# A change to a kernel

A Trainium2 kernel in Tile. Each change is traced through the code before it is run; then its result is given, and at the end why.

## The inputs

From the reference program:

~~~python
D_MODEL = 1024
BATCH = 1
SEQ = 512
DEPTH = 1
A_HEADS = 8
A_HEAD_DIM = 64
IDX_HEADS = 8
IDX_DIM = 64
TOPK_MAX = 256
Q_BLOCK = 128
ROPE_THETA = 10000.0
B_HEADS = 4
B_KEY_DIM = 128
B_VAL_DIM = 128
CONV_WIDTH = 4
CHUNK = 64
D_FF = 2816
MACARON_WEIGHT = 0.5
DEEPNORM_ALPHA = (2.0 * DEPTH) ** 0.25
DEEPNORM_BETA = (8.0 * DEPTH) ** -0.25
LN_EPS = 1e-5
RMS_EPS = 1e-6
N_MOD = 9
MIX_WIDTH = A_HEADS * A_HEAD_DIM + B_HEADS * B_VAL_DIM
IN_SPLITS = (A_HEADS * A_HEAD_DIM, A_HEAD_DIM, A_HEAD_DIM,
             IDX_HEADS * IDX_DIM, IDX_DIM, IDX_HEADS,
             B_HEADS * B_KEY_DIM, B_HEADS * B_KEY_DIM, B_HEADS * B_VAL_DIM,
             B_HEADS * B_VAL_DIM, B_HEADS, B_HEADS)
IN_WIDTH = sum(IN_SPLITS)
CONV_CH = 2 * B_HEADS * B_KEY_DIM + B_HEADS * B_VAL_DIM
kernel_name = "hymba_dsa_gdn_macaron_deepnorm_adaln"
~~~

The reference program's inputs, by name, type and shape:

~~~text
x: float32 [1, 512, 1024]
c: float32 [1, 1024]
positions: int32 [1, 512]
w_ada: float32 [1, 1024, 9216]
b_ada: float32 [1, 9216]
ffn1_w1: float32 [1, 1024, 2816]
ffn1_w3: float32 [1, 1024, 2816]
ffn1_w2: float32 [1, 2816, 1024]
ln1_g: float32 [1, 1024]
ln1_b: float32 [1, 1024]
w_in: float32 [1, 1024, 3280]
conv_w: float32 [1, 4, 1536]
a_log: float32 [1, 4]
dt_bias: float32 [1, 4]
dn_norm_g: float32 [1, 128]
w_out: float32 [1, 1024, 1024]
ln2_g: float32 [1, 1024]
ln2_b: float32 [1, 1024]
ffn2_w1: float32 [1, 1024, 2816]
ffn2_w3: float32 [1, 1024, 2816]
ffn2_w2: float32 [1, 2816, 1024]
ln3_g: float32 [1, 1024]
ln3_b: float32 [1, 1024]
~~~

## The kernel

This version passes the check below. Parts that the changes do not touch are left out, as marked.

~~~python
import heapq
import math
from contextlib import ExitStack
import numpy as np
import concourse.bass as bass
import concourse.tile as tile
from concourse import mybir
from concourse._compat import with_exitstack
F32 = mybir.dt.float32
F32R = mybir.dt.float32r
I32 = mybir.dt.int32
AF = mybir.ActivationFunctionType
ALU = mybir.AluOpType
P = 128
T = 512
D = 1024
KD = D // P
DFF = 2816
NF = DFF // P
G0 = 3
NBIG, NW, NRAW = 70, 4, 5
ALPHA = 2.0 ** 0.25
LN_EPS = 1e-5
RMS_EPS = 1e-6
NEG = -1.0e30
GONE = -3.0e38
PI = 3.1415925
SH1, SC1, G1, SH2, SC2, G2, SH3, SC3, G3 = range(9)
ADA_ORDER = (G1, SH2, SC2, G2, SH3, SC3, G3)
PAR = {}
# ... lines 31 to 35 left out
NPAR = _n
CST = {}
# ... lines 38 to 41 left out
NCST = _n
# ... lines 43 to 45 left out
    def put(name, a):
        c[:, CST[name][0]:CST[name][1]] = a
# ... lines 48 to 57 left out
def cols(v):
    return np.asarray(v).reshape(-1, P).T
# ... lines 60 to 72 left out
    def put(name, a):
        par[:, PAR[name][0]:PAR[name][1]] = a
# ... lines 75 to 109 left out
class Tile_:
    def __init__(s, pool, shape, dtype, tag, name, limit):
        s.pool, s.shape, s.dtype, s.tag, s.name, s.limit = pool, tuple(shape), dtype, tag, name, limit
        s.real = None
        s.width = int(np.prod(shape[1:]))
        s.log = []
        s.ops = []
    def get(s):
        if s.real is None:
            s.real = s.pool.tile(list(s.shape), s.dtype, tag=s.tag, name=s.name)
        return s.real
    def view(s):
        dims, st = [], 1
        for n in reversed(s.shape):
            dims.append((st, n))
            st *= n
        return View(s, (), 0, dims[::-1], s.dtype)
class View:
    def __init__(s, tile_, chain, off, dims, dtype):
        s.tile, s.chain, s.off, s.dims, s.dtype = tile_, chain, off, dims, dtype
    shape = property(lambda s: tuple(n for _, n in s.dims))
    def _new(s, step, off=None, dims=None, dtype=None):
        return View(s.tile, s.chain + (step,), s.off if off is None else off,
                    s.dims if dims is None else dims, dtype or s.dtype)
# ... lines 134 to 146 left out
    def bitcast(s, dtype):
        return s._new(("bitcast", dtype), dtype=dtype)
    def unsqueeze(s, ax):
        return s._new(("unsqueeze", ax), dims=s.dims[:ax] + [(0, 1)] + s.dims[ax:])
    def broadcast_to(s, shape):
        dims = [(st if n == m else 0, m) for (st, n), m in zip(s.dims, shape)]
        return s._new(("broadcast_to", list(shape)), dims=dims)
    def rearrange(s, pattern, **kw):
        left, right = pattern.split("->")
        def parse(x):
            res, group = [], None
            for w in x.replace("(", " ( ").replace(")", " ) ").split():
                if w == "(":
                    group = []
                elif w == ")":
                    res.append(group)
                    group = None
                elif group is not None:
                    group.append(w)
                else:
                    res.append([w])
            return res
        names = {}
        for grp, (st, n) in zip(parse(left), s.dims):
            known = 1
            for w in grp:
                known *= kw.get(w, 1)
            sizes = [kw.get(w, n // known) if len(grp) > 1 else n for w in grp]
            for w, m in zip(reversed(grp), reversed(sizes)):
                names[w] = (st, m)
                st *= m
        dims = []
        for grp in parse(right):
            st, n = names[grp[-1]]
            for w in reversed(grp[:-1]):
                n *= names[w][1]
            dims.append((st, n))
        return s._new(("rearrange", pattern, kw), dims=dims)
    def box(s):
        w = s.tile.width
        p0, c0 = divmod(s.off, w)
        p1, c1 = p0, c0
# ... lines 189 to 197 left out
    def free(s):
        n = 1
        for _, m in s.dims[1:]:
            n *= m
        return n
    def real(s):
        a = s.tile.get()
        for step in s.chain:
            if step[0] == "get":
                a = a[step[1]]
            elif step[0] == "rearrange":
                a = a.rearrange(step[1], **step[2])
            else:
                a = getattr(a, step[0])(step[1])
        return a
# ... lines 213 to 216 left out
    def __init__(s, g, name):
        s.g, s.name = g, name
    def __getattr__(s, meth):
        return lambda *a, **k: s.g.add(s.name, meth, a, k)
SILU_SET, EXP_SET = 1, 2
class Graph:
    def __init__(s, tc):
        s.tc, s.nc = tc, tc.nc
        s.ops = []
        for n in ("vector", "scalar", "gpsimd", "tensor", "sync"):
            setattr(s, n, Engine(s, n))
        s.boost = 0
        s.pe, s.ahead = [], 130
        s.limits = {}
    def tile(s, pool, shape, dtype, tag, name, limit=None):
        t = Tile_(pool, shape, dtype, tag, name, limit)
        if limit:
            s.limits[tag] = limit
        return t.view()
    def ext(s, ap):
        t = Tile_(None, ap.shape, ap.dtype, None, "ext", None)
        t.real = ap
        return t.view()
    def add(s, eng, meth, a, k):
        o = Op()
        o.i, o.eng, o.meth, o.args, o.kw = len(s.ops), eng, meth, a, k
        vs = [x for x in a if isinstance(x, View)]
        outs = vs[:1]
        ins = vs[1:]
        if meth == "tensor_tensor_reduce":
            outs.append(ins.pop())
        for key, x in k.items():
            if isinstance(x, View):
                (outs if key == "accum_out" else ins).append(x)
        o.outs, o.ins = outs, ins
        deps = set()
        for v, wr in [(x, False) for x in ins] + [(x, True) for x in outs]:
            t = v.tile
            if t.pool is None:
                continue
            b = v.box()
            if t.tag == "p":
                b = (0, P - 1, 0, t.width - 1)
            keep = []
            for (oo, ob, ow) in t.log:
                over = ob[0] <= b[1] and b[0] <= ob[1] and ob[2] <= b[3] and b[2] <= ob[3]
                if over and (wr or ow) and oo is not o:
                    deps.add(oo)
                    if wr and b[0] <= ob[0] and ob[1] <= b[1] and b[2] <= ob[2] and ob[3] <= b[3]:
                        continue
                keep.append((oo, ob, ow))
            keep.append((o, b, wr))
            t.log = keep
            t.ops.append(o)
        deps.discard(o)
        if not deps and any(v.tile.tag == "t" for v in outs) and len(s.pe) > s.ahead:
            deps.add(s.pe[-s.ahead])
        if eng == "tensor":
            s.pe.append(o)
        o.deps = deps
        o.tiles = {v.tile for v in ins + outs if v.tile.pool is not None}
        s.price(o)
        o.prio = o.i - s.boost
        o.users = []
        s.ops.append(o)
        return o
    def price(s, o):
# ... lines 284 to 318 left out
        else:
# ... lines 320 to 325 left out
            o.cost = max(c, 0.07)
    def order(s):
        for o in s.ops:
            o.ndep, o.ready = len(o.deps), 0.0
# ... lines 330 to 349 left out
        done = [False] * len(s.ops)
# ... lines 351 to 433 left out
        s.makespan = max(o.end for o in s.ops)
        return res
    def emit(s, seq):
        real = lambda x: x.real() if isinstance(x, View) else x
        with s.tc.manual_schedule():
            for o in seq:
                getattr(getattr(s.nc, o.eng), o.meth)(*[real(x) for x in o.args],
                                                      **{k: real(v) for k, v in o.kw.items()})
class Build:
    def __init__(s, ctx, tc, d, out, dbg=None):
        s.g = s.nc = Graph(tc)
        s.d = {k: s.g.ext(v) for k, v in d.items()}
        s.out = s.g.ext(out)
        s.dbg = {k: s.g.ext(v) for k, v in (dbg or {}).items()}
        pool = lambda n, b, **k: ctx.enter_context(tc.tile_pool(name=n, bufs=b, **k))
        s.const = pool("const", 1)
        s.big = pool("big", NBIG)
        s.wr = pool("wr", NW)
        s.wraw = pool("wraw", NRAW)
        s.dram = pool("dram", 1, space=bass.MemoryType.DRAM)
        s.small = pool("small", 10)
        s.acc = pool("acc", 3)
        s.ps = pool("ps", 8, space=bass.MemoryType.PSUM)
        s.uid = 0
    def name(s, n):
        s.uid += 1
        return f"{n}_{s.uid}"
    def t(s, n="t", dt=F32):
        return s.g.tile(s.big, [P, T], dt, "t", s.name(n), NBIG)
    def bank(s, n="p"):
        return s.g.tile(s.ps, [P, T], F32, "p", s.name(n), 8)
    def sm(s, w, n="sm", tag=None, dt=F32):
        big = w > 64
        return s.g.tile(s.acc if big else s.small, [P, w], dt, tag or f"s{w}", s.name(n), 3 if big else 10)
    def keep(s, w, n, dt=F32):
        return s.g.tile(s.const, [P, w], dt, n, n)
    def c_(s, name):
        a, b = CST[name]
        return s.cst[:, a:b]
    def p_(s, name, i=None):
        a, b = PAR[name]
        return s.par[:, a:b] if i is None else s.par[:, a + i:a + i + 1]
    def split(s, src, n="x"):
        nc = s.nc
        hi, lo = s.t(n + "h", F32R), s.t(n + "l", F32R)
        nc.scalar.activation(hi, src, AF.Copy)
        nc.vector.tensor_sub(lo, src, hi.bitcast(F32))
        return hi, lo
    def wload(s, src, n):
        nc = s.nc
        raw = s.g.tile(s.wraw, [P, 1024], F32, "raw", s.name("raw"), NRAW)
        nc.sync.dma_start(raw[:, :n], src)
        return raw
    def weights(s, src, n):
        nc = s.nc
        raw = s.wload(src, n)
        hi = s.g.tile(s.wr, [P, 1024], F32R, "hi", s.name("hi"), NW)
        nc.scalar.activation(hi[:, :n], raw[:, :n], AF.Copy)
        lo = s.g.tile(s.wr, [P, 1024], F32R, "lo", s.name("lo"), NW)
        nc.vector.tensor_sub(lo[:, :n], raw[:, :n], hi[:, :n].bitcast(F32))
        return hi, lo
    def mm3(s, out, wh, wl, xh, xl, start, stop):
        mm = s.nc.tensor.matmul
        mm(out, wh, xh, start=start, stop=False)
        mm(out, wh, xl, start=False, stop=False)
        mm(out, wl, xh, start=False, stop=stop)
    def setup(s):
        nc = s.nc
        s.par = s.keep(NPAR, "par")
        s.cst = s.keep(NCST, "cst")
        nc.gpsimd.dma_start(s.par, s.d["par"])
        nc.gpsimd.dma_start(s.cst, s.d["cst"])
        s.sc = s.keep(8, "silu_c")
        nc.scalar.activation(s.sc, s.p_("c"), AF.Silu)
        s.mod = {}
    def ada(s, ch):
        nc = s.nc
        acc = s.sm(256, "acc")
        av = acc.rearrange("p (g c) -> p g c", g=2)
        for q in range(2):
            raw = s.wload(s.d["wada"][2 * ch + q], 1024).rearrange("p (g k c) -> p g k c", g=2, k=4)
            for k in range(4):
                col = s.sc[:, 4 * q + k:4 * q + k + 1]
                if q == k == 0:
                    nc.vector.tensor_scalar(av, raw[:, :, 0, :], col, None, op0=ALU.mult)
                else:
                    nc.vector.scalar_tensor_tensor(av, raw[:, :, k, :], col, av, op0=ALU.mult, op1=ALU.add)
        pp = s.bank("ada")
        for g in range(2):
            nc.tensor.matmul(pp[:, g:g + 1], acc[:, g * P:(g + 1) * P], s.c_("ones")[:, 0:1], start=True, stop=True)
        if ch < 8:
            m = s.keep(2, f"mod1_{ch}")
            nc.vector.tensor_add(m, pp[:, 0:2], s.p_("bada")[:, 2 * ch:2 * ch + 2])
            s.mod[SH1, ch], s.mod[SC1, ch] = m[:, 0:1], m[:, 1:2]
            nc.vector.tensor_scalar(m[:, 1:2], m[:, 1:2], 1.0, None, op0=ALU.add)
        else:
            v, q = ADA_ORDER[(ch - 8) // 4], (ch - 8) % 4
            if q == 0:
                s.mod[v] = s.keep(8, f"mod_{v}")
            nc.vector.tensor_add(s.mod[v][:, 2 * q:2 * q + 2], pp[:, 0:2], s.p_("bada")[:, 2 * ch:2 * ch + 2])
    def ada_some(s, n):
        for _ in range(n):
            if s.ada_next < 36:
                s.ada(s.ada_next)
                s.ada_next += 1
    def glu(s, p1, p3):
        nc = s.nc
        a = s.t("sil")
        nc.scalar.activation(a, p1, AF.Silu)
        nc.vector.tensor_mul(a, a, p3)
        return s.split(a, "h")
    def first_group(s, src, us, halves):
        banks = [s.bank("g") for _ in range(6)]
        skew = 3 if len(halves) > 1 else 0
        ws = {}
        def go(k, c0, c1):
            uh, ul = us(k)
            for b in range(6):
                wh, wl = ws[k](b)
                s.mm3(banks[b][:, c0:c1], wh, wl, uh[:, c0:c1], ul[:, c0:c1],
                      k == 0 and c0 == 0, k == KD - 1 and c1 == T)
        for k in range(KD + skew):
            if k < KD:
                us(k)
                if skew and k < 2:
                    ws[k] = s.weights_big(src[k])
                else:
                    ws[k] = s.weights_of(src[k])
                go(k, *halves[0])
            if skew and k >= skew:
                go(k - skew, *halves[1])
                del ws[k - skew]
        return banks
    def weights_of(s, src):
        wh, wl = s.weights(src, 768)
        return lambda b: (wh[:, b * P:(b + 1) * P], wl[:, b * P:(b + 1) * P])
    def weights_big(s, src):
        nc = s.nc
        ts = []
        for o, n in ((0, 512), (512, 256)):
            raw = s.t("wb")
            nc.sync.dma_start(raw[:, :n], src[:, o:o + n])
            hi, lo = s.t("wbh", F32R), s.t("wbl", F32R)
            nc.scalar.activation(hi[:, :n], raw[:, :n], AF.Copy)
            nc.vector.tensor_sub(lo[:, :n], raw[:, :n], hi[:, :n].bitcast(F32))
            ts.append((hi, lo))
        def get(b):
            hi, lo = ts[b // 4]
            o = (b % 4) * P
            return hi[:, o:o + P], lo[:, o:o + P]
        return get
    def ffn(s, n, us, halves, ada_plan, res):
        nc = s.nc
        hs = []
        banks = s.first_group(s.d[f"f{n}a"], us, halves)
        banks = [banks[2 * g:2 * g + 2] for g in range(G0)]
        for p1, p3 in banks:
            hs.append(s.glu(p1, p3))
        for f in range(NF - G0):
            p1, p3 = s.bank("p1"), s.bank("p3")
            for b, pb in enumerate((p1, p3)):
                wh, wl = s.weights(s.d[f"f{n}b"][2 * f + b], 1024)
                for k in range(KD):
                    uh, ul = us(k)
                    o = k * P
                    s.mm3(pb, wh[:, o:o + P], wl[:, o:o + P], uh, ul, k == 0, k == KD - 1)
            hs.append(s.glu(p1, p3))
            s.ada_some(ada_plan(f))
        for dt in range(KD):
            src = s.d[f"f{n}c"][dt]
            ws = [s.weights(src[:, q * 1024:min(q * 1024 + 1024, NF * P)], min(1024, NF * P - q * 1024)) for q in range(3)]
            for c0, c1 in halves_of(dt):
                y = s.bank("y")
                for f in range(NF):
                    wh, wl = ws[f // 8]
                    o = (f % 8) * P
                    s.mm3(y[:, c0:c1], wh[:, o:o + P], wl[:, o:o + P], hs[f][0][:, c0:c1], hs[f][1][:, c0:c1],
                          f == 0, f == NF - 1)
                res(dt, y, c0, c1)
            s.ada_some(ada_plan(100 + dt))
    def rsqrt(s, v, w, n=3):
        nc = s.nc
        y, t, nv = s.sm(w, "rs"), s.sm(w, "rs"), s.sm(w, "rs")
        yi = y.bitcast(I32)
        nc.vector.tensor_scalar(yi, v.bitcast(I32), 1, None, op0=ALU.logical_shift_right)
        nc.vector.tensor_scalar(yi, yi, -1, 0x5F3759DF, op0=ALU.mult, op1=ALU.add)
        nc.vector.tensor_scalar(nv, v, -0.5, None, op0=ALU.mult)
        for _ in range(n):
            nc.vector.tensor_mul(t, y, y)
            nc.vector.tensor_mul(t, t, nv)
            nc.vector.scalar_tensor_tensor(y, t, 1.5, y, op0=ALU.add, op1=ALU.mult)
        return y
    def ln_begin(s):
        s.s1, s.s2 = s.t("s1"), s.t("s2")
        s.rs = {}
    def ln_add(s, dt, r, c0, c1):
        nc = s.nc
        s.rs[dt] = r
        if dt == 0:
            nc.gpsimd.tensor_copy(s.s1, r)
            nc.scalar.activation(s.s2, r, AF.Square)
            return
        last = dt == KD - 1
        sq = s.t("sq")
        nc.scalar.activation(sq[:, c0:c1], r[:, c0:c1], AF.Square)
        e = nc.vector if last else nc.gpsimd
        e.tensor_add(s.s1[:, c0:c1], s.s1[:, c0:c1], r[:, c0:c1])
        e.tensor_add(s.s2[:, c0:c1], s.s2[:, c0:c1], sq[:, c0:c1])
    def ln_stats(s, c0, c1):
        nc = s.nc
        n = (c1 - c0) // P
        st = s.bank("st")
        for i in range(n):
            for j, src in enumerate((s.s1, s.s2)):
                nc.tensor.matmul(st[:, j * n + i:j * n + i + 1], src[:, c0 + i * P:c0 + (i + 1) * P],
                                 s.c_("ones")[:, 0:1], start=True, stop=True)
        m = s.sm(2 * n, "m")
        nc.vector.tensor_scalar(m, st[:, 0:2 * n], 1.0 / D, None, op0=ALU.mult)
        v = s.sm(n, "v")
        nc.vector.tensor_mul(v, m[:, 0:n], m[:, 0:n])
        nc.vector.tensor_sub(v, m[:, n:2 * n], v)
        nc.vector.tensor_scalar(v, v, 0.0, LN_EPS, op0=ALU.max, op1=ALU.add)
        y = s.rsqrt(v, n)
        rows = s.bank("rows")
        for j, src in enumerate((m, y)):
            for i in range(n):
                nc.tensor.matmul(rows[:, (j * n + i) * P:(j * n + i + 1) * P],
                                 src[:, i:i + 1].broadcast_to([P, P]), s.c_("ident"), start=True, stop=True)
        return rows[:, 0:n * P], rows[:, n * P:2 * n * P]
def halves_of(dt):
    return ((0, 256), (256, 512)) if dt == KD - 1 else ((0, 512),)
ALL = ((0, 512),)
HALF = ((0, 256), (256, 512))
def body(s):
    nc = s.nc
    s.setup()
    s.ada_next = 8
    xs, u1 = [], [None] * KD
    def us1(k):
        if u1[k] is None:
            xs.append(s.t("x"))
            nc.gpsimd.dma_start(xs[k], s.d["xT"][k])
            s.ada(k)
            u = s.t("u")
            nc.vector.tensor_scalar(u, xs[k], s.mod[SC1, k], s.mod[SH1, k], op0=ALU.mult, op1=ALU.add)
            u1[k] = s.split(u, "u")
        return u1[k]
    s.ln_begin()
    g1h = s.keep(8, "g1h")
    def res1(dt, y, c0, c1):
        if c0 == 0:
            if dt == 0:
                nc.vector.tensor_scalar(g1h, s.mod[G1], 0.5, None, op0=ALU.mult)
            if dt == 3:
                angles(s)
            nc.gpsimd.tensor_scalar(xs[dt], xs[dt], ALPHA, None, op0=ALU.mult)
        r = xs[dt]
        nc.vector.scalar_tensor_tensor(r[:, c0:c1], y[:, c0:c1], g1h[:, dt:dt + 1], xs[dt][:, c0:c1],
                                       op0=ALU.mult, op1=ALU.add)
        s.ln_add(dt, r, c0, c1)
    s.ffn(1, us1, ALL, lambda f: 1 if f < 100 else 2, res1)
    def ln_apply(g, b, sc, sh, need_u=True):
        A, B, C, E = (s.keep(8, f"ln_{n}_{s.uid}") for n in "ABCE")
        if need_u:
            nc.vector.scalar_tensor_tensor(A, sc, 1.0, g, op0=ALU.add, op1=ALU.mult)
            nc.vector.scalar_tensor_tensor(B, sc, 1.0, b, op0=ALU.add, op1=ALU.mult)
            nc.vector.tensor_add(B, B, sh)
            nc.vector.tensor_scalar(C, g, ALPHA, None, op0=ALU.mult)
            nc.vector.tensor_scalar(E, b, ALPHA, None, op0=ALU.mult)
        rs = s.rs
        us = [(s.t("uh", F32R), s.t("ul", F32R)) for _ in range(KD)] if need_u else None
        for c0, c1 in HALF:
            mean, rstd = s.ln_stats(c0, c1)
            for k in range(KD):
                z = rs[k][:, c0:c1]
                nc.vector.tensor_sub(z, z, mean)
                nc.vector.tensor_mul(z, z, rstd)
                if need_u:
                    u = s.t("u")[:, c0:c1]
                    nc.vector.tensor_scalar(u, z, A[:, k:k + 1], B[:, k:k + 1], op0=ALU.mult, op1=ALU.add)
                    nc.scalar.activation(us[k][0][:, c0:c1], u, AF.Copy)
                    nc.vector.tensor_sub(us[k][1][:, c0:c1], u, us[k][0][:, c0:c1].bitcast(F32))
                    nc.gpsimd.tensor_scalar(z, z, C[:, k:k + 1], E[:, k:k + 1], op0=ALU.mult, op1=ALU.add)
                else:
                    nc.vector.tensor_scalar(z, z, g[:, k:k + 1], b[:, k:k + 1], op0=ALU.mult, op1=ALU.add)
                    nc.gpsimd.dma_start(s.out[k][:, c0:c1], z)
        return us
    u2 = ln_apply(s.p_("ln1g"), s.p_("ln1b"), s.mod[SC2], s.mod[SH2])
    if "x1" in s.dbg:
        for k in range(KD):
            nc.gpsimd.dma_start(s.dbg["x1"][k], s.rs[k])
    xs = [s.rs[k] for k in range(KD)]
    att, dno = mixer(s, u2)
    u2 = None
    s.ln_begin()
    def res2(dt, y, c0, c1):
        r = xs[dt]
        nc.vector.scalar_tensor_tensor(r[:, c0:c1], y[:, c0:c1], s.mod[G2][:, dt:dt + 1], r[:, c0:c1],
                                       op0=ALU.mult, op1=ALU.add)
        s.ln_add(dt, r, c0, c1)
    ks = att + dno
    for dt in range(KD):
        wh, wl = s.weights(s.d["wout"][dt], 1024)
        for c0, c1 in halves_of(dt):
            y = s.bank("y")
            for k in range(KD):
                s.mm3(y[:, c0:c1], wh[:, k * P:(k + 1) * P], wl[:, k * P:(k + 1) * P],
                      ks[k][0][:, c0:c1], ks[k][1][:, c0:c1], k == 0, k == KD - 1)
            res2(dt, y, c0, c1)
    att = dno = ks = None
    u3 = ln_apply(s.p_("ln2g"), s.p_("ln2b"), s.mod[SC3], s.mod[SH3])
    if "x2" in s.dbg:
        for k in range(KD):
            nc.gpsimd.dma_start(s.dbg["x2"][k], s.rs[k])
    xs3 = [s.rs[k] for k in range(KD)]
    s.ln_begin()
    g3h = s.keep(8, "g3h")
    def res3(dt, y, c0, c1):
        if dt == 0:
            nc.vector.tensor_scalar(g3h, s.mod[G3], 0.5, None, op0=ALU.mult)
        r = xs3[dt]
        nc.vector.scalar_tensor_tensor(r[:, c0:c1], y[:, c0:c1], g3h[:, dt:dt + 1], r[:, c0:c1],
                                       op0=ALU.mult, op1=ALU.add)
        s.ln_add(dt, r, c0, c1)
    s.ffn(2, lambda k: u3[k], HALF, lambda f: 0, res3)
    ln_apply(s.p_("ln3g"), s.p_("ln3b"), None, None, need_u=False)
def angles(s):
    nc = s.nc
    pi32 = s.t("pos", I32)
    nc.gpsimd.dma_start(pi32, s.d["pos"].broadcast_to([P, T]))
    ang = s.t("ang")
    nc.vector.tensor_copy(ang, pi32)
    nc.vector.tensor_scalar(ang, ang, s.c_("freq"), None, op0=ALU.mult)
    res = []
    C1 = 6.28125
    C2 = float(np.float32(np.float64(2 * np.pi - C1)).view(np.uint32) & 0xFFFFF000)
    C2 = float(np.array([int(C2)], np.uint32).view(np.float32)[0])
    C3 = float(np.float32(2 * np.pi - C1 - C2))
    MAGIC = 12582912.0
    for name, quarter in (("cos", 0.25), ("sin", 0.0)):
        n = s.t("n")
        nc.vector.tensor_scalar(n, ang, 1.0 / (2 * math.pi), quarter, op0=ALU.mult, op1=ALU.add)
        nc.vector.tensor_scalar(n, n, MAGIC, MAGIC, op0=ALU.add, op1=ALU.subtract)
        r = s.t(name)
        nc.vector.scalar_tensor_tensor(r, n, -C1, ang, op0=ALU.mult, op1=ALU.add)
        nc.vector.scalar_tensor_tensor(r, n, -C2, r, op0=ALU.mult, op1=ALU.add)
        nc.vector.scalar_tensor_tensor(r, n, -C3, r, op0=ALU.mult, op1=ALU.add)
        if quarter:
            nc.vector.tensor_scalar(r, r, math.pi / 2, PI, op0=ALU.add, op1=ALU.min)
            nc.vector.tensor_scalar(r, r, -PI, None, op0=ALU.max)
        else:
            nc.vector.tensor_scalar(r, r, -PI, PI, op0=ALU.max, op1=ALU.min)
        nc.scalar.activation(r, r, AF.Sin)
        res.append(r)
    s.cos, s.sin = res
def rope(s, a, b, n=P):
    nc = s.nc
    c, si = s.cos[:n], s.sin[:n]
    t1, t2, t3, t4 = (s.t("rp") for _ in range(4))
    nc.vector.tensor_mul(t1[:n], a[:n], c)
    nc.vector.tensor_mul(t2[:n], b[:n], si)
    nc.vector.tensor_sub(t1[:n], t1[:n], t2[:n])
    nc.gpsimd.tensor_mul(t3[:n], b[:n], c)
    nc.gpsimd.tensor_mul(t4[:n], a[:n], si)
    nc.gpsimd.tensor_add(t3[:n], t3[:n], t4[:n])
    return t1, t3
def twice(s, dr):
    nc = s.nc
    x = s.t("st")
    for r in range(2):
        nc.gpsimd.dma_start(x[r * 64:r * 64 + 64], dr.rearrange("b p t -> (b p) t"))
    return x
def q_stacks(s, a, b, name):
    nc = s.nc
    sa, sb = s.t("ca"), s.t("cb")
    nc.scalar.activation(sa, a, AF.Copy)
    nc.scalar.activation(sb, b, AF.Copy)
    dr = s.g.tile(s.dram, [4, 2, 32, T], F32, name, name)
    for half, x in enumerate(rope(s, sa, sb)):
        nc.gpsimd.dma_start(dr[:, half], x)
    res = []
    for h in range(4):
        x, st = twice(s, dr[h]), s.t("qs", F32R)
        nc.scalar.activation(st, x, AF.Copy)
        nc.vector.tensor_sub(st[64:], x[64:], st[64:].bitcast(F32))
        res.append(st)
    return res
def k_stacks(s, a, b):
    nc = s.nc
    dr = s.g.tile(s.dram, [2, 2, 32, T], F32, "kst", "kst")
    for half, x in enumerate(rope(s, a, b, 64)):
        nc.gpsimd.dma_start(dr[:, half], x[:64])
    return [s.split(twice(s, dr[w]), "ks") for w in range(2)]
def project(s, us, i, n=2):
    res = []
    for b in range(n):
        wh, wl = s.weights(s.d["winb"][i + b], 1024)
        pb = s.bank("pj")
        for k in range(KD):
            uh, ul = us[k]
            s.mm3(pb, wh[:, k * P:(k + 1) * P], wl[:, k * P:(k + 1) * P], uh, ul, k == 0, k == KD - 1)
        res.append(pb)
    return res
def conv_silu(s, pb, tile_i):
    nc = s.nc
    y = s.t("cv")
    w = lambda j: s.cvw[:, 4 * tile_i + j:4 * tile_i + j + 1]
    nc.scalar.activation(y, pb, AF.Identity, scale=w(3))
    for j in (2, 1, 0):
        sh = 3 - j
        nc.vector.scalar_tensor_tensor(y[:, sh:], pb[:, :T - sh], w(j), y[:, sh:], op0=ALU.mult, op1=ALU.add)
    th = s.t("th")
    nc.scalar.activation(th, y, AF.Tanh)
    nc.vector.scalar_tensor_tensor(y, th, 1.0, y, op0=ALU.add, op1=ALU.mult)
    return y
def gates(s, tok):
    nc = s.nc
    v4 = lambda x: x.rearrange("p (c h) -> p c h", c=4)
    gt = s.t("gt")
    used = iter(range(32))
    def n():
        i = next(used)
        return gt[:, 16 * i:16 * i + 16]
    bc = lambda x: x.unsqueeze(1).broadcast_to([P, 4, 4])
    xb, e, t, z, z2, p = n(), n(), n(), n(), n(), n()
    nc.vector.tensor_add(v4(xb), tok[:, :, 72:76], bc(s.p_("dtb")))
    nc.vector.tensor_scalar(t, xb, -1.0, None, op0=ALU.mult)
    nc.vector.tensor_max(t, t, xb)
    nc.scalar.activation(e, t, AF.Exp, scale=-1.0)
    nc.vector.tensor_scalar(t, e, 2.0, None, op0=ALU.add)
    nc.vector.reciprocal(t, t)
# ... lines 865 to 871 left out
    nc.vector.scalar_tensor_tensor(p, xb, 0.0, p, op0=ALU.max, op1=ALU.add)
    ea = s.sm(4, "ea")
    nc.scalar.activation(ea, s.p_("alog"), AF.Exp)
    la = s.keep(16, "la")
    nc.vector.scalar_tensor_tensor(v4(la), v4(p), -1.0, bc(ea), op0=ALU.mult, op1=ALU.mult)
    bb, b2, num = n(), n(), n()
    nc.vector.tensor_copy(v4(bb), tok[:, :, 76:80])
    nc.vector.tensor_scalar(b2, bb, -1.0, None, op0=ALU.mult)
    nc.vector.tensor_max(b2, b2, bb)
    nc.scalar.activation(b2, b2, AF.Exp, scale=-1.0)
# ... lines 882 to 885 left out
    nc.vector.tensor_mul(beta, num, b2)
    return la, beta
def index_scores(s, qi, ki, wi, qt):
    nc = s.nc
    w = (qt + 1) * P
    acc = s.t("sc")
    for h in range(8):
        pb = s.bank("ix")
        q = qi[h][:, qt * P:w]
        nc.tensor.matmul(pb[:, :w], q, ki[0][:, :w], start=True, stop=False)
        nc.tensor.matmul(pb[:, :w], q, ki[1][:, :w], start=False, stop=True)
        r = s.t("rl")
        nc.scalar.activation(r[:, :w], pb[:, :w], AF.Relu)
# ... lines 899 to 901 left out
        else:
            nc.vector.scalar_tensor_tensor(acc[:, :w], r[:, :w], col, acc[:, :w], op0=ALU.mult, op1=ALU.add)
    nc.vector.tensor_add(acc[:, w - P:w], acc[:, w - P:w], s.c_("cneg"))
    return acc
def index_bias(s, accs):
    nc = s.nc
    for _ in range(16):
        for acc, w in accs:
            m8 = s.sm(8, "m8")
            nc.vector.max(m8, acc[:, :w])
            nc.vector.match_replace(acc[:, :w], m8, acc[:, :w], GONE)
    for acc, w in accs:
        nc.vector.tensor_scalar(acc[:, :w], acc[:, :w], -2.0e38, NEG, op0=ALU.is_gt, op1=ALU.mult)
def attend(s, q, k, vh, vl, bias, qt, att):
    nc = s.nc
    w = (qt + 1) * P
    for g in range(2):
        ps = []
        for h in range(4 * g, 4 * g + 4):
            pb = s.bank("lg")
            qq = q[h][:, qt * P:w]
            nc.tensor.matmul(pb[:, :w], qq, k[0][:, :w], start=True, stop=False)
            nc.tensor.matmul(pb[:, :w], qq, k[1][:, :w], start=False, stop=True)
            x = s.t("x")
            mx, nm, sm = s.sm(1, "mx"), s.sm(1, "nm"), s.sm(1, "sum")
            nc.vector.tensor_tensor_reduce(x[:, :w], pb[:, :w], bias[:, :w], 1.0, GONE, ALU.add, ALU.max, mx)
            nc.vector.tensor_scalar(nm, mx, -0.125, None, op0=ALU.mult)
            nc.scalar.activation(x[:, :w], x[:, :w], AF.Exp, bias=nm, scale=0.125, accum_out=sm)
            nc.vector.reciprocal(sm, sm)
            nc.vector.tensor_scalar(x[:, :w], x[:, :w], sm, None, op0=ALU.mult)
            ps.append(x)
        o = s.bank("pv")
        for sb in range(qt + 1):
            tp = s.bank("pt")
            for i in range(4):
                nc.tensor.transpose(tp[:, i * P:(i + 1) * P], ps[i][:, sb * P:(sb + 1) * P], s.c_("ident"))
            th, tl = s.split(tp, "pt")
            s.mm3(o, vh[:, sb * P:(sb + 1) * P], vl[:, sb * P:(sb + 1) * P], th, tl, sb == 0, sb == qt)
        for i in range(4):
            h = 4 * g + i
            r0 = (h % 2) * 64
            hi, lo = att[h // 2]
            dst = slice(qt * P, w)
            src = o[r0:r0 + 64, i * P:(i + 1) * P]
            nc.scalar.activation(hi[r0:r0 + 64, dst], src, AF.Copy)
            nc.vector.tensor_sub(lo[r0:r0 + 64, dst], src, hi[r0:r0 + 64, dst].bitcast(F32))
def mixer(s, us):
    nc = s.nc
    banks = s.first_group(s.d["wina"], lambda k: us[k], HALF)
    k1, k2 = s.t("k1"), s.t("k2")
    nc.scalar.activation(k1, banks[0], AF.Copy)
    nc.scalar.activation(k2, banks[1], AF.Copy)
    ka, ki = k_stacks(s, k1, k2)
    qi = q_stacks(s, banks[2], banks[3], "qi0") + q_stacks(s, banks[4], banks[5], "qi1")
    tb = s.bank("tk")
    for c in range(4):
        nc.tensor.transpose(tb[:, c * P:(c + 1) * P], k2[:, c * P:(c + 1) * P], s.c_("ident"))
    tok = tb.rearrange("p (c f) -> p c f", c=4)
    wi = s.keep(32, "wi")
    nc.vector.tensor_scalar(wi.rearrange("p (c h) -> p c h", c=4), tok[:, :, 64:72], 8 ** -0.5 * 64 ** -0.5, None,
                            op0=ALU.mult)
    la, beta = gates(s, tok)
    tb = s.bank("tv")
    for c in range(4):
        nc.tensor.transpose(tb[:, c * P:(c + 1) * P], k1[:, c * P:(c + 1) * P], s.c_("ident"))
    va = tb.rearrange("p (c f) -> p c f", c=4)[:, :, 64:128]
    vh, vl = s.t("vh", F32R), s.t("vl", F32R)
    vh4, vl4 = (x.rearrange("p (c f) -> p c f", c=4) for x in (vh, vl))
    for r in range(2):
        nc.scalar.activation(vh4[:, :, r * 64:r * 64 + 64], va, AF.Copy)
        nc.vector.tensor_sub(vl4[:, :, r * 64:r * 64 + 64], va, vh4[:, :, r * 64:r * 64 + 64].bitcast(F32))
    s.cvw = s.keep(48, "cvw")
    nc.vector.tensor_scalar(s.cvw, s.p_("conv"), 0.5, None, op0=ALU.mult)
    cum = s.bank("cum")
    for j, m in enumerate(("triu", "sl", "ones")):
        nc.tensor.matmul(cum[:, 16 * j:16 * j + 16], s.c_(m), la, start=True, stop=True)
    dec = s.keep(48, "dec")
    nc.scalar.activation(dec, cum[:, :48], AF.Exp)
    gcol, kdec, glast = dec[:, 0:16], dec[:, 16:32], dec[:, 32:48]
    kT, vT, qT = [], [], []
    def heads(lst, base, ti):
        for g in range(2):
            for b, pb in enumerate(project(s, us, base + 2 * g)):
                lst.append(conv_silu(s, pb, ti + 2 * g + b))
    heads(kT, 0, 4)
# ... lines 987 to 990 left out
    for g in range(2):
        pa = project(s, us, 12 + 2 * g)
        qa += q_stacks(s, pa[0], pa[1], f"qa{g}")
    zs = []
# ... lines 995 to 1014 left out
    for h in range(4):
        sq = s.t("sq")
        nc.gpsimd.tensor_mul(sq, qT[h], qT[h])
        for c in range(4):
            nc.tensor.matmul(pq[:, c * 4 + h:c * 4 + h + 1], sq[:, c * P:(c + 1) * P], s.c_("ones")[:, 0:1],
                             start=True, stop=True)
    nc.vector.tensor_copy(ss[:, 16:32], pq[:, 0:16])
    nc.vector.tensor_scalar(ss, ss, RMS_EPS, None, op0=ALU.add)
    rn = s.rsqrt(ss, 32)
    nm = s.keep(96, "nm")
    rki, e1, ekd, ng, rq = (nm[:, 16 * j:16 * j + 16] for j in range(5))
    nc.vector.tensor_mul(rki, ss[:, 0:16], rn[:, 0:16])
    nc.vector.tensor_mul(e1, rn[:, 0:16], rn[:, 0:16])
    nc.vector.tensor_mul(e1, e1, beta)
    nc.vector.tensor_mul(ekd, e1, kdec)
    nc.vector.tensor_scalar(ng, gcol, -1.0, None, op0=ALU.mult)
    nc.vector.tensor_scalar(rq, rn[:, 16:32], 128 ** -0.5, None, op0=ALU.mult)
    bc4 = lambda x: x.unsqueeze(1).broadcast_to([P, 4, P])
    h4 = lambda x: x.rearrange("p (h i) -> p h i", h=4)
    kd, vr, aq, F = [], [], [], []
    dF = s.g.tile(s.dram, [4, P * T + 1024], F32, "dF", "dF")
    for c in range(4):
        for h in range(4):
            i = c * 4 + h
            nc.scalar.activation(kb[c][:, h * P:(h + 1) * P], kb[c][:, h * P:(h + 1) * P], AF.Identity,
                                 scale=ekd[:, i:i + 1])
        kd.append(kb[c])
        pb = s.bank("vt")
        v = s.t("vr")
        for h in range(4):
            nc.tensor.transpose(pb[:, h * P:(h + 1) * P], vT[h][:, c * P:(c + 1) * P], s.c_("ident"))
        for h in range(4):
            i = c * 4 + h
            nc.scalar.activation(v[:, h * P:(h + 1) * P], pb[:, h * P:(h + 1) * P], AF.Identity,
                                 scale=rki[:, i:i + 1])
        vr.append(v)
        lam = s.t("lam")
        eb = s.bank("eb")
        for h in range(4):
            i = c * 4 + h
            nc.gpsimd.tensor_scalar(lam[:, h * P:(h + 1) * P], s.c_("sl"), la[:, i:i + 1], None, op0=ALU.mult)
            nc.tensor.matmul(eb[:, h * P:(h + 1) * P], lam[:, h * P:(h + 1) * P], s.c_("triu"), start=True, stop=True)
        er = s.t("er")
        nc.scalar.activation(er, eb, AF.Exp)
        nc.gpsimd.tensor_mul(h4(er), h4(er), bc4(s.c_("triu")))
        for h in range(4):
            i = c * 4 + h
            nc.gpsimd.tensor_scalar(er[:, h * P:(h + 1) * P], er[:, h * P:(h + 1) * P], e1[:, i:i + 1], None,
                                    op0=ALU.mult)
        kk, kq = s.bank("kk"), s.bank("kq")
        for h in range(4):
            kc = kT[h][:, c * P:(c + 1) * P]
            nc.tensor.matmul(kk[:, h * P:(h + 1) * P], kc, kc, start=True, stop=True)
            nc.tensor.matmul(kq[:, h * P:(h + 1) * P], kc, qT[h][:, c * P:(c + 1) * P], start=True, stop=True)
        f, a = s.t("F"), s.t("aq")
        nc.vector.tensor_mul(f, kk, er)
        nc.vector.tensor_mul(a, kq, er)
        nc.sync.dma_start(dF[c, 0:P * T].rearrange("(p f) -> p f", p=P), f)
        F.append(f)
        aq.append(a)
    bl = s.t("bl")[:, 0:256]
    for c in range(4):
        for h in range(4):
            i = c * 4 + h
            nc.sync.dma_start(bl[i * 8:i * 8 + 8].rearrange("b (j i) -> b j i", j=16),
                              diag_src(dF, c, h))
    Y, YT, tmp = (s.t(t)[:, 0:256] for t in ("Y", "YT", "ytmp"))
    sq3 = lambda x: x.rearrange("p (a b) -> p a b", a=16)
    nc.gpsimd.memset(Y, 0.0)
    nc.gpsimd.memset(Y[:, 0:256:17], 1.0)
    b3, y3, t3 = sq3(bl), sq3(Y), sq3(tmp)
    for j in range(15):
# ... lines 1087 to 1091 left out
    X, XT = [], []
    for src, lst, nme in ((Y, X, "dX"), (YT, XT, "dXT")):
        dY = s.g.tile(s.dram, [16, 8, 16, 16], F32, nme, nme)
        nc.sync.dma_start(dY.rearrange("u b i j -> (u b) (i j)"), src)
        for c in range(4):
            x = s.t("X")
            nc.gpsimd.memset(x, 0.0)
            for b in range(8):
                nc.sync.dma_start(h4(x)[16 * b:16 * b + 16, :, 16 * b:16 * b + 16],
                                  dY[4 * c:4 * c + 4, b].rearrange("u i j -> i u j"))
            lst.append(x)
    for m in (32, 64, 128):
        for c in range(4):
            lm = s.t("lm")
            nc.gpsimd.tensor_mul(h4(lm), h4(F[c]), bc4(s.c_(f"m{m}")))
            p1 = s.bank("y1")
            sl = [slice(h * P, (h + 1) * P) for h in range(4)]
# ... lines 1109 to 1128 left out
    S = None
    sl = [slice(h * P, (h + 1) * P) for h in range(4)]
    for c in range(4):
        cs = slice(c * P, (c + 1) * P)
        R = vr[c]
# ... lines 1134 to 1165 left out
        if c:
            for h in range(4):
                i = c * 4 + h
                nc.vector.scalar_tensor_tensor(o[:, sl[h]], pqs[:, sl[h]], gcol[:, i:i + 1], o[:, sl[h]],
                                               op0=ALU.mult, op1=ALU.add)
        ms = s.sm(4, "ms")
        for h in range(4):
            junk = s.t("junk")
            nc.scalar.activation(junk[:, :P], o[:, sl[h]], AF.Square, accum_out=ms[:, h:h + 1])
        rq4 = rq[:, 4 * c:4 * c + 4]
        v = s.sm(4, "mv")
        nc.vector.tensor_mul(v, rq4, rq4)
        nc.vector.tensor_mul(v, v, ms)
# ... lines 1179 to 1181 left out
        for h in range(4):
            nc.vector.tensor_scalar(o[:, sl[h]], o[:, sl[h]], cf[:, h:h + 1], None, op0=ALU.mult)
        pt = s.bank("ot")
        for h in range(4):
            nc.tensor.transpose(pt[:, sl[h]], o[:, sl[h]], s.c_("ident"))
        of = s.t("of")
        for h in range(4):
            nc.vector.scalar_tensor_tensor(of[:, sl[h]], pt[:, sl[h]], dng, zs[h][:, cs], op0=ALU.mult, op1=ALU.mult)
            hi, lo = dno[h]
            nc.scalar.activation(hi[:, cs], of[:, sl[h]], AF.Copy)
            nc.vector.tensor_sub(lo[:, cs], of[:, sl[h]], hi[:, cs].bitcast(F32))
        if c < 3:
            S = Sn
    for name, lst in (("attn", att), ("dn", dno)):
        if name in s.dbg:
            for j, (hi, lo) in enumerate(lst):
                x = s.t("dbg")
                nc.vector.tensor_add(x, hi.bitcast(F32), lo.bitcast(F32))
                nc.gpsimd.dma_start(s.dbg[name][j], x)
    return att, dno
def diag_src(dF, c, h):
    step = 16 * T + 16
    a = dF[c, h * P:h * P + 8 * step].rearrange("(b r) -> b r", r=step)
    return a[:, 0:16 * T].rearrange("b (j q) -> b j q", q=T)[:, :, 0:16]
@with_exitstack
def tile_layer(ctx: ExitStack, tc, d, out, dbg=None):
    b = Build(ctx, tc, d, out, dbg)
    body(b)
    b.g.emit(b.g.order())
def kernel(**inputs):
    import concourse.bacc as bacc
    from concourse.bass_utils import run_bass_kernel_spmd
    nc = bacc.Bacc("TRN2", target_bir_lowering=False, num_devices=1)
    arrays, aps = {}, {}
    for name, a in lay(inputs).items():
        a = np.ascontiguousarray(a)
        key = f"in_{name}_dram"
        arrays[key] = a
        aps[name] = nc.dram_tensor(key, a.shape, mybir.dt.from_np(a.dtype), kind="ExternalInput").ap()
    out = nc.dram_tensor("out_0_dram", (KD, P, T), F32, kind="ExternalOutput").ap()
    with tile.TileContext(nc) as tc:
        tile_layer(tc, aps, out)
    r = run_bass_kernel_spmd(nc, [arrays], core_ids=[0])
    y = np.asarray(r.results[0]["out_0_dram"])
    return np.ascontiguousarray(y.reshape(D, T).T).reshape(1, T, D)
~~~

## The check

Each version is built for the chip and then run in the instruction-level simulator with its race detector on. The run must end, and the outputs must be finite and agree with the reference within bounds. A version can fail by a data race, a semaphore race, a deadlock, NaN or inf, wrong values, a read of memory that it has not written, or a refusal by the build. The simulator fills memory that was never written with NaN and refuses most reads of bytes that still belong to an earlier tile. Tile gives a tile its slot at its first write; tiles of one tag take their slots in the order in which the code first writes them, while other ready work may be reordered; a deadlock over slots is found when the kernel is built.

## Change 1, to the kernel above

~~~diff
--- before.py
+++ after.py
@@ -484,13 +484,13 @@
         raw = s.g.tile(s.wraw, [P, 1024], F32, "raw", s.name("raw"), NRAW)
         nc.sync.dma_start(raw[:, :n], src)
         return raw
-    def weights(s, src, n):
+    def weights(s, src, n, pool=False):
         nc = s.nc
         raw = s.wload(src, n)
         hi = s.g.tile(s.wr, [P, 1024], F32R, "hi", s.name("hi"), NW)
         nc.scalar.activation(hi[:, :n], raw[:, :n], AF.Copy)
         lo = s.g.tile(s.wr, [P, 1024], F32R, "lo", s.name("lo"), NW)
-        nc.vector.tensor_sub(lo[:, :n], raw[:, :n], hi[:, :n].bitcast(F32))
+        (nc.gpsimd if pool else nc.vector).tensor_sub(lo[:, :n], raw[:, :n], hi[:, :n].bitcast(F32))
         return hi, lo
     def mm3(s, out, wh, wl, xh, xl, start, stop):
         mm = s.nc.tensor.matmul
@@ -547,14 +547,13 @@
         skew = 3 if len(halves) > 1 else 0
         ws = {}
         def go(k, c0, c1):
-            uh, ul = us(k)
+            uh, ul = us(k, c0, c1)
             for b in range(6):
                 wh, wl = ws[k](b)
                 s.mm3(banks[b][:, c0:c1], wh, wl, uh[:, c0:c1], ul[:, c0:c1],
                       k == 0 and c0 == 0, k == KD - 1 and c1 == T)
         for k in range(KD + skew):
             if k < KD:
-                us(k)
                 if skew and k < 2:
                     ws[k] = s.weights_big(src[k])
                 else:
@@ -630,7 +629,7 @@
         nc = s.nc
         s.rs[dt] = r
         if dt == 0:
-            nc.gpsimd.tensor_copy(s.s1, r)
+            nc.gpsimd.tensor_scalar(s.s1, r, 1.0, 0.0, op0=ALU.mult, op1=ALU.add)
             nc.scalar.activation(s.s2, r, AF.Square)
             return
         last = dt == KD - 1
@@ -639,12 +638,12 @@
         e = nc.vector if last else nc.gpsimd
         e.tensor_add(s.s1[:, c0:c1], s.s1[:, c0:c1], r[:, c0:c1])
         e.tensor_add(s.s2[:, c0:c1], s.s2[:, c0:c1], sq[:, c0:c1])
-    def ln_stats(s, c0, c1):
+    def ln_stats(s, sums, c0, c1):
         nc = s.nc
         n = (c1 - c0) // P
         st = s.bank("st")
         for i in range(n):
-            for j, src in enumerate((s.s1, s.s2)):
+            for j, src in enumerate(sums):
                 nc.tensor.matmul(st[:, j * n + i:j * n + i + 1], src[:, c0 + i * P:c0 + (i + 1) * P],
                                  s.c_("ones")[:, 0:1], start=True, stop=True)
         m = s.sm(2 * n, "m")
@@ -669,7 +668,7 @@
     s.setup()
     s.ada_next = 8
     xs, u1 = [], [None] * KD
-    def us1(k):
+    def us1(k, *_):
         if u1[k] is None:
             xs.append(s.t("x"))
             nc.gpsimd.dma_start(xs[k], s.d["xT"][k])
@@ -686,7 +685,7 @@
                 nc.vector.tensor_scalar(g1h, s.mod[G1], 0.5, None, op0=ALU.mult)
             if dt == 3:
                 angles(s)
-            nc.gpsimd.tensor_scalar(xs[dt], xs[dt], ALPHA, None, op0=ALU.mult)
+            nc.gpsimd.tensor_scalar(xs[dt], xs[dt], ALPHA, 1.0, op0=ALU.mult, op1=ALU.mult)
         r = xs[dt]
         nc.vector.scalar_tensor_tensor(r[:, c0:c1], y[:, c0:c1], g1h[:, dt:dt + 1], xs[dt][:, c0:c1],
                                        op0=ALU.mult, op1=ALU.add)
@@ -700,24 +699,32 @@
             nc.vector.tensor_add(B, B, sh)
             nc.vector.tensor_scalar(C, g, ALPHA, None, op0=ALU.mult)
             nc.vector.tensor_scalar(E, b, ALPHA, None, op0=ALU.mult)
-        rs = s.rs
-        us = [(s.t("uh", F32R), s.t("ul", F32R)) for _ in range(KD)] if need_u else None
-        for c0, c1 in HALF:
-            mean, rstd = s.ln_stats(c0, c1)
-            for k in range(KD):
-                z = rs[k][:, c0:c1]
-                nc.vector.tensor_sub(z, z, mean)
-                nc.vector.tensor_mul(z, z, rstd)
-                if need_u:
-                    u = s.t("u")[:, c0:c1]
-                    nc.vector.tensor_scalar(u, z, A[:, k:k + 1], B[:, k:k + 1], op0=ALU.mult, op1=ALU.add)
-                    nc.scalar.activation(us[k][0][:, c0:c1], u, AF.Copy)
-                    nc.vector.tensor_sub(us[k][1][:, c0:c1], u, us[k][0][:, c0:c1].bitcast(F32))
-                    nc.gpsimd.tensor_scalar(z, z, C[:, k:k + 1], E[:, k:k + 1], op0=ALU.mult, op1=ALU.add)
-                else:
-                    nc.vector.tensor_scalar(z, z, g[:, k:k + 1], b[:, k:k + 1], op0=ALU.mult, op1=ALU.add)
-                    nc.gpsimd.dma_start(s.out[k][:, c0:c1], z)
-        return us
+        rs, sums = s.rs, (s.s1, s.s2)
+        us = [None] * KD
+        stats, done = {}, set()
+        def apply(k, c0=0, c1=T):
+            if (k, c0) in done or c1 - c0 == T:
+                return us[k]
+            done.add((k, c0))
+            if c0 not in stats:
+                stats[c0] = s.ln_stats(sums, c0, c1)
+            mean, rstd = stats[c0]
+            z = rs[k][:, c0:c1]
+            nc.vector.tensor_sub(z, z, mean)
+            nc.vector.tensor_mul(z, z, rstd)
+            if need_u:
+                if us[k] is None:
+                    us[k] = (s.t("uh", F32R), s.t("ul", F32R))
+                u = s.t("u")[:, c0:c1]
+                nc.scalar.activation(u, z, AF.Identity, scale=A[:, k:k + 1], bias=B[:, k:k + 1])
+                nc.scalar.activation(us[k][0][:, c0:c1], u, AF.Copy)
+                nc.vector.tensor_sub(us[k][1][:, c0:c1], u, us[k][0][:, c0:c1].bitcast(F32))
+                nc.gpsimd.tensor_scalar(z, z, C[:, k:k + 1], E[:, k:k + 1], op0=ALU.mult, op1=ALU.add)
+            else:
+                nc.scalar.activation(z, z, AF.Identity, scale=g[:, k:k + 1], bias=b[:, k:k + 1])
+                nc.sync.dma_start(s.out[k][:, c0:c1], z)
+            return us[k]
+        return apply
     u2 = ln_apply(s.p_("ln1g"), s.p_("ln1b"), s.mod[SC2], s.mod[SH2])
     if "x1" in s.dbg:
         for k in range(KD):
@@ -755,8 +762,11 @@
         nc.vector.scalar_tensor_tensor(r[:, c0:c1], y[:, c0:c1], g3h[:, dt:dt + 1], r[:, c0:c1],
                                        op0=ALU.mult, op1=ALU.add)
         s.ln_add(dt, r, c0, c1)
-    s.ffn(2, lambda k: u3[k], HALF, lambda f: 0, res3)
-    ln_apply(s.p_("ln3g"), s.p_("ln3b"), None, None, need_u=False)
+    s.ffn(2, u3, HALF, lambda f: 0, res3)
+    fin = ln_apply(s.p_("ln3g"), s.p_("ln3b"), None, None, need_u=False)
+    for c0, c1 in HALF:
+        for k in range(KD):
+            fin(k, c0, c1)
 def angles(s):
     nc = s.nc
     pi32 = s.t("pos", I32)
@@ -801,7 +811,7 @@
     nc = s.nc
     x = s.t("st")
     for r in range(2):
-        nc.gpsimd.dma_start(x[r * 64:r * 64 + 64], dr.rearrange("b p t -> (b p) t"))
+        nc.sync.dma_start(x[r * 64:r * 64 + 64], dr.rearrange("b p t -> (b p) t"))
     return x
 def q_stacks(s, a, b, name):
     nc = s.nc
@@ -810,7 +820,7 @@
     nc.scalar.activation(sb, b, AF.Copy)
     dr = s.g.tile(s.dram, [4, 2, 32, T], F32, name, name)
     for half, x in enumerate(rope(s, sa, sb)):
-        nc.gpsimd.dma_start(dr[:, half], x)
+        nc.sync.dma_start(dr[:, half], x)
     res = []
     for h in range(4):
         x, st = twice(s, dr[h]), s.t("qs", F32R)
@@ -822,15 +832,15 @@
     nc = s.nc
     dr = s.g.tile(s.dram, [2, 2, 32, T], F32, "kst", "kst")
     for half, x in enumerate(rope(s, a, b, 64)):
-        nc.gpsimd.dma_start(dr[:, half], x[:64])
+        nc.sync.dma_start(dr[:, half], x[:64])
     return [s.split(twice(s, dr[w]), "ks") for w in range(2)]
 def project(s, us, i, n=2):
     res = []
     for b in range(n):
-        wh, wl = s.weights(s.d["winb"][i + b], 1024)
+        wh, wl = s.weights(s.d["winb"][i + b], 1024, pool=True)
         pb = s.bank("pj")
         for k in range(KD):
-            uh, ul = us[k]
+            uh, ul = us(k)
             s.mm3(pb, wh[:, k * P:(k + 1) * P], wl[:, k * P:(k + 1) * P], uh, ul, k == 0, k == KD - 1)
         res.append(pb)
     return res
@@ -928,7 +938,7 @@
             nc.vector.tensor_scalar(nm, mx, -0.125, None, op0=ALU.mult)
             nc.scalar.activation(x[:, :w], x[:, :w], AF.Exp, bias=nm, scale=0.125, accum_out=sm)
             nc.vector.reciprocal(sm, sm)
-            nc.vector.tensor_scalar(x[:, :w], x[:, :w], sm, None, op0=ALU.mult)
+            nc.scalar.activation(x[:, :w], x[:, :w], AF.Identity, scale=sm)
             ps.append(x)
         o = s.bank("pv")
         for sb in range(qt + 1):
@@ -947,7 +957,7 @@
             nc.vector.tensor_sub(lo[r0:r0 + 64, dst], src, hi[r0:r0 + 64, dst].bitcast(F32))
 def mixer(s, us):
     nc = s.nc
-    banks = s.first_group(s.d["wina"], lambda k: us[k], HALF)
+    banks = s.first_group(s.d["wina"], us, HALF)
     k1, k2 = s.t("k1"), s.t("k2")
     nc.scalar.activation(k1, banks[0], AF.Copy)
     nc.scalar.activation(k2, banks[1], AF.Copy)
@@ -1052,15 +1062,15 @@
         eb = s.bank("eb")
         for h in range(4):
             i = c * 4 + h
-            nc.gpsimd.tensor_scalar(lam[:, h * P:(h + 1) * P], s.c_("sl"), la[:, i:i + 1], None, op0=ALU.mult)
+            nc.gpsimd.tensor_scalar(lam[:, h * P:(h + 1) * P], s.c_("sl"), la[:, i:i + 1], 1.0, op0=ALU.mult, op1=ALU.mult)
             nc.tensor.matmul(eb[:, h * P:(h + 1) * P], lam[:, h * P:(h + 1) * P], s.c_("triu"), start=True, stop=True)
         er = s.t("er")
         nc.scalar.activation(er, eb, AF.Exp)
         nc.gpsimd.tensor_mul(h4(er), h4(er), bc4(s.c_("triu")))
         for h in range(4):
             i = c * 4 + h
-            nc.gpsimd.tensor_scalar(er[:, h * P:(h + 1) * P], er[:, h * P:(h + 1) * P], e1[:, i:i + 1], None,
-                                    op0=ALU.mult)
+            nc.gpsimd.tensor_scalar(er[:, h * P:(h + 1) * P], er[:, h * P:(h + 1) * P], e1[:, i:i + 1], 1.0,
+                                    op0=ALU.mult, op1=ALU.mult)
         kk, kq = s.bank("kk"), s.bank("kq")
         for h in range(4):
             kc = kT[h][:, c * P:(c + 1) * P]
@@ -1207,7 +1217,9 @@
 def tile_layer(ctx: ExitStack, tc, d, out, dbg=None):
     b = Build(ctx, tc, d, out, dbg)
     body(b)
-    b.g.emit(b.g.order())
+    seq = b.g.order()
+    tile_layer.makespan = b.g.makespan
+    b.g.emit(seq)
 def kernel(**inputs):
     import concourse.bacc as bacc
     from concourse.bass_utils import run_bass_kernel_spmd
~~~

### Trace

1. The hunks in order.
 - `weights` gains `pool`; when set, the `lo` subtraction (tag "lo", 4 slots) runs on `gpsimd`.
 - `first_group`: `go` calls `us(k, c0, c1)`, and the early `us(k)` is gone.
 - `ln_add`, dt 0: `gpsimd.tensor_copy` becomes `gpsimd.tensor_scalar` (×1, +0).
 - `ln_stats` takes `sums`.
 - `us1` accepts extra arguments.
 - `res1`: the second scalar becomes 1.0 with mult.
 - `ln_apply` returns a lazy `apply`; the affine moves to ScalarE and the output DMA to `sync`.
 - `body`: passes `u3` and loops over `fin`.
 - `twice`, `q_stacks`, `k_stacks`: DMAs move to `sync`.
 - `project`: `us(k)` and `pool=True`.
 - `attend`: scaling by `sm` moves to ScalarE.
 - `mixer`: passes `us`.
 - `lam` and `er`: second scalar 1.0.
 - `tile_layer`: stores `makespan`.

2. `weights(pool=True)`. The operands are `raw` (tag "raw"), `hi` bitcast to F32 and `lo` in F32R, all SBUF tiles. The Trainium skill bars GpSimd from PSUM, and none of these is in PSUM. The subtraction is elementwise, so each Q7 core stays on its own 16 partitions. `raw` comes from a DMA and `hi` from ScalarE, both cross-engine producers that Tile's tracking orders. Writing F32R from `gpsimd` is new: earlier `lo` writers were `vector`. No printed line forbids that output type, and the value is the same difference, so only a residual doubt about the builder is left.

3. `first_group` in `ffn(1)`. `halves = ALL`, so `skew = 0`. At k=0, `weights_of` runs, then `go(0,0,512)` calls `us1(0,0,512)`, which appends `xs[0]`. At k=4 `xs` holds four entries before its append; at k=7 seven. So `xs[k]` indexes correctly. The "raw" order is now one weight tile, then two ada tiles. `ada` consumes its two raws without needing a later one, and five slots cover three. The ada bank is written before the six group banks at k=0, and at k≥1 needs one bank beside six: 7 of 8, then the next after release.

4. `first_group` with `HALF`, `skew = 3`. Step k calls `go(k,0,256)` for k<8 and `go(k-3,256,512)` for k≥3.
 - k=0: `apply(0,0,256)`: not in `done`, 256 ≠ 512, so `stats[0]` is made and half 0 of `us[0]` is written. The matmuls read `uh[:, 0:256]` only.
 - k=3: `apply(3,0,256)`, then `apply(0,256,512)` makes `stats[256]` and fills columns 256 to 511 of `us[0]`.
 - k=10: `apply(7,256,512)`.
 
 All 16 (k, half) pairs are therefore traced inside `first_group`. Later `us(k)` has c0=0, c1=512: it returns `us[k]` at once, both halves written earlier in code. No matmul reads an unwritten half.

5. Do the lazy statistics overrun the eight PSUM slots? Formerly both stats finished before the six banks opened. First writes of tag "p" now go: st(0), rows(0), six group banks, which is eight. st(0) has one reader, `nc.vector.tensor_scalar(m, st[:, 0:2 * n], ...)`, and that precedes rows(0), so its slot is free. At k=3 st(256) is the ninth tile and takes that slot. Live then: six groups, rows(0), st(256), eight in all. rows(256) is the tenth. rows(0) is still needed by `apply(4..7,0,256)`, and the groups until the end. st(256) is released by its `m` read, which depends on nothing later than itself, so rows(256) takes its slot. Live: six, rows(0), rows(256). No further "p" tile is first written until the group ends, when its banks drain. The chain never waits on later code, so it closes at exactly eight, with no spare.

6. Could the weight slots join that into a cycle? At step k=6, the hi/lo tiles of k=2 must go; k=0 and 1 live in "t" through `weights_big`. Tiles 2, 3, 4, 5 fill four slots. k=2 frees after `go(2,256,512)` in step 5, earlier in code, and needs `apply(2,256,512)`, thus rows(256) from step 3. Everything points backwards.

7. Accumulation flags. `start` is `k == 0 and c0 == 0`; a start clears the whole bank's bits on the written quadrants, as the Trainium skill says in PSUM. The 256–511 columns then begin with clear bits and overwrite. `go(0,256,512)` at step 3 follows, and `if t.tag == "p"` widens the box to the full bank, so the graph keeps that order. The stats matmuls use other banks.

8. Captured state. `rs, sums = s.rs, (s.s1, s.s2)` is bound before the following `ln_begin`, which replaces both attributes. Would `u3`, called inside `ffn(2)` after `ln_begin`, read the new empty sums? The tuple holds the old views, so it does not. `xs` and `xs3` alias the `rs` tiles, which `apply` rescales to `C*z+E` in place. `res2` and `res3` come after `first_group` in code, and the logs order them behind those writes. For `fin`, `s.rs` and sums are those `res3` filled; the loops cover 2×8 pairs.

9. ScalarE affine. `activation(u, z, AF.Identity, scale=A[:, k:k + 1], bias=B[:, k:k + 1])` computes A*z+B, matching the old op; the Trainium skill on ScalarE allows per-partition pointer operands for both. `Identity` with a pointer scale and `Exp` with a pointer bias already occur in `conv_silu` and `attend`. Keyword views enter `ins`, so A, B and `sm` are dependencies. In `attend`, `sm` is written by `accum_out`, inverted by `reciprocal`, then read: tracked. The final `activation(z, z, ...)` uses g and b from `par`, loaded in `setup`.

10. `gpsimd.tensor_scalar` changes: ×1.0 and +0.0 leave values unchanged. `lam` mixes a pointer and an immediate; `add` lists output first, then `sl` and `la`, so reads are logged. All are in SBUF.

11. DMAs on `sync`. `dr[:, half]` is [4,32,512] written from 128 rows of 2 KiB, far under the 65,535-descriptor limit, no cast or transpose. The read in `twice` of the same DRAM needs the writers' completion: `dr` is a pool tile, so both the graph log and Tile see it. Can a waiting store on `sync` block a weight load that the store needs? Emission is one serial order in which each op follows its dependencies, so a blocked queue head waits for its data only on earlier ops. The body of `order` is partly left out.

12. `project` takes `us(k)`; printed callers pass `mixer`'s `us`. Lines 987–990 and 995–1014 are left out, and nothing is inferred from them. `tile_layer.makespan` sets an attribute after `order()` defines it.

13. Weighing. The riskiest new access is rows(256), first written while six groups and rows(0) hold their slots; the sole `m` read of st(256) frees the eighth. Next comes the F32R write on `gpsimd`. No traced line leads to a fault, so the forecast is that the version passes.

Verdict before the run: it passes the check (chance of passing: 82 in 100).

### Result

The version passed the check.

## Why change 1 passed

A near version read memory that it had not written, or went out of bounds:

~~~text
RuntimeError: Attempt to read data for sbuf tensor s1_1382_158 (id: 38) accessed memory that's uninitialized
~~~

From that version to this one:

~~~diff
--- before.py
+++ after.py
@@ -639,10 +639,10 @@
         e.tensor_add(s.s1[:, c0:c1], s.s1[:, c0:c1], r[:, c0:c1])
         e.tensor_add(s.s2[:, c0:c1], s.s2[:, c0:c1], sq[:, c0:c1])
-    def ln_stats(s, c0, c1):
+    def ln_stats(s, sums, c0, c1):
         nc = s.nc
         n = (c1 - c0) // P
         st = s.bank("st")
         for i in range(n):
-            for j, src in enumerate((s.s1, s.s2)):
+            for j, src in enumerate(sums):
                 nc.tensor.matmul(st[:, j * n + i:j * n + i + 1], src[:, c0 + i * P:c0 + (i + 1) * P],
                                  s.c_("ones")[:, 0:1], start=True, stop=True)
@@ -700,5 +700,5 @@
             nc.vector.tensor_scalar(C, g, ALPHA, None, op0=ALU.mult)
             nc.vector.tensor_scalar(E, b, ALPHA, None, op0=ALU.mult)
-        rs = s.rs
+        rs, sums = s.rs, (s.s1, s.s2)
         us = [None] * KD
         stats, done = {}, set()
@@ -708,5 +708,5 @@
             done.add((k, c0))
             if c0 not in stats:
-                stats[c0] = s.ln_stats(c0, c1)
+                stats[c0] = s.ln_stats(sums, c0, c1)
             mean, rstd = stats[c0]
             z = rs[k][:, c0:c1]
~~~

The place most likely to break is the moment at which the LayerNorm sums are looked up. `apply` is now lazy: `ln_stats` runs when `first_group` first asks for a half, not inside `ln_apply`. Before `s.ffn(2, u3, HALF, lambda f: 0, res3)`, `body` calls `s.ln_begin()`, which rebinds `s.s1` and `s.s2` to new tiles that only `res3` fills, later in that same ffn.

`rs, sums = s.rs, (s.s1, s.s2)` binds the old tiles inside `ln_apply`, and `for j, src in enumerate(sums)` reads those.

The near version called `s.ln_stats(c0, c1)` and looped over `(s.s1, s.s2)`. Its matmul on behalf of `u3` therefore took the new `s1` before `ln_add` had written it. The message names `s1_1382_158` and "uninitialized". It does not name the call site; the `u3` call is the likely one, because `u2` is first used in `mixer`, before the next `ln_begin`, and no `ln_begin` follows the last `ln_apply`.

The original kernel read `s.s1` late too, but ran both halves inside `ln_apply`, before any rebinding.

That the unwritten memory may not be read here comes from the checker's message; the binding order comes from the code.

On a chip. No chip run of this version is shown, and a pass in the simulator leaves that open.

The trace in hindsight. The outcome and its main reason hold. Step 8 decided it: it asked whether `u3`, called after `ln_begin`, would "read the new empty sums" and closed this with the captured tuple, which is exactly the line the near version lacks.

Recounted: 16 (k, half) pairs; st(256) is the ninth "p" tile and rows(256) the tenth, with six groups and two rows banks making eight.

Step 13 ranks rows(256) as riskiest, while the near version failed at step 8's place. The pass settles for the checker the F32R write on `gpsimd` (step 2) and the bank count (step 5). Step 11's queue argument rested on `order`, partly left out.

To carry over. When an eager computation becomes a closure called later, check every attribute it reads at call time against rebinding in between, here `ln_begin` replacing `s.s1` and `s.s2` before `u3` is first called.
